# A change to a kernel

A Trainium2 kernel in raw Bass. Each change is traced through the code before it is run; then its result is given, and at the end why.

## The inputs

From the reference program:

~~~python
D_MODEL = 1024
BATCH = 1
SEQ = 1024
DEPTH = 1
DEC_BATCH = 8
DEC_SEQ = 4
PAST_LEN = 1024
PAGE_SIZE = 128
PLE_DIM = 256
GROUP_W = D_MODEL // 4
CONV_W = 3
POOL_WINDOWS = (2, 4, 8, 16)
POOL_GW = GROUP_W // len(POOL_WINDOWS)
POOL_BUF = max(POOL_WINDOWS) - 1
DSA_HEADS = 4
DSA_HD = GROUP_W // DSA_HEADS
IDX_HEADS = 8
IDX_HD = 64
IDX_SCALE = IDX_HEADS ** -0.5 * IDX_HD ** -0.5
TOPK_MAX = 256
DIFF_HEADS = 4
DIFF_VD = GROUP_W // DIFF_HEADS
DIFF_QD = DIFF_VD // 2
D_FF = 2816
Q_BLOCK = 128
EPS = 1e-6
SPLIT_SIZES = (GROUP_W, GROUP_W, GROUP_W,
               GROUP_W,
               DSA_HEADS * DSA_HD, DSA_HD, DSA_HD,
               IDX_HEADS * IDX_HD, IDX_HEADS, IDX_HD,
               DIFF_HEADS * 2 * DIFF_QD, DIFF_HEADS * 2 * DIFF_QD, DIFF_HEADS * DIFF_VD)
D_IN = sum(SPLIT_SIZES)
kernel_name = 'hymba_style_hybrid_decode_step'
~~~

The reference program's inputs, by name, type and shape:

~~~text
x_prompt: float32 [1, 1024, 1024]
x_sample: float32 [8, 4, 1024]
state_conv_a: float32 [1, 8, 2, 256]
state_pool: float32 [1, 8, 15, 256]
state_ffn: float32 [1, 8, 2, 2816]
cache_c_k: float32 [80, 1, 128, 64]
cache_c_v: float32 [80, 1, 128, 64]
cache_c_idx: float32 [80, 1, 128, 64]
cache_d_k: float32 [80, 1, 128, 4, 64]
cache_d_v: float32 [80, 1, 128, 4, 64]
page_table: int32 [8, 8]
p_prompt: float32 [1, 1, 1024, 256]
p_sample: float32 [1, 8, 4, 256]
norm_mix: float32 [1, 1024]
w_in: float32 [1, 1024, 2760]
conv_a: float32 [1, 3, 256]
pool_maps: float32 [1, 4, 64, 64]
pool_scale: float32 [1, 256]
diff_lambda: float32 [1, 4, 32]
diff_subln: float32 [1, 64]
w_out: float32 [1, 1024, 1024]
norm_ffn: float32 [1, 1024]
w_gate: float32 [1, 1024, 2816]
w_up: float32 [1, 1024, 2816]
conv_ffn: float32 [1, 3, 2816]
w_down: float32 [1, 2816, 1024]
norm_ple: float32 [1, 1024]
w_ple_gate: float32 [1, 1024, 1024]
w_ple: float32 [1, 256, 1024]
norm_final: float32 [1024]
~~~

## The kernel

This version passes the check below. Parts that the changes do not touch are left out, as marked.

~~~python
import math
from contextlib import ExitStack
import numpy as np
import concourse.bass as bass
from concourse import mybir
P = 128
D = 1024
KC = D // P
SEQ, DB, DT = 1024, 8, 4
NS = DB * DT
NT = SEQ + NS
TC = NT // 3
QT = SEQ // P
PAST, PAGE = 1024, 128
NPG = PAST // PAGE
NK = PAST + NS
# ... lines 17 to 20 left out
HD = 64
# ... lines 22 to 29 left out
KA, KB, QI, CQ, DK, DQ, CV, DV = 8, 9, 10, 14, 16, 18, 20, 21
# ... lines 31 to 37 left out
TILES = list(range(TOPK // P, QT))
SC_AT = {i: sum((j + 1) * P for j in TILES if j < i) for i in TILES}
SC_S = sum((j + 1) * P for j in TILES)
SC_N = SC_S + NK
NTOP = len(TILES) + 1
# ... lines 43 to 48 left out
    at, out = 0, {}
# ... lines 50 to 59 left out
def build(nc, d):
# ... lines 61 to 63 left out
    with ExitStack() as ctx:
        def sb(name, shape, dt=f32):
            return ctx.enter_context(nc.sbuf_tensor(name, shape, dt))
        def sem(name):
            return ctx.enter_context(nc.semaphore(name))
        arena_at = (nc.sbuf_base + 31) // 32 * 32
        arena = sb("arena", [P, 2 * KC * NT])
        xh = nc.alloc_sbuf_tensor_at("xh", [P, KC, NT], f32r, offset=arena_at)
        xl = nc.alloc_sbuf_tensor_at("xl", [P, KC, NT], f32r, offset=arena_at + 4 * KC * NT)
        taken = [0]
        def carve(n):
            taken[0] += n
            assert taken[0] <= 2 * KC * NT
            return arena[:, taken[0] - n:taken[0]]
        vtok = carve((QT + 1) * 384).rearrange("p (t f) -> p t f", f=384)
        SC = carve(SC_N)
        YF = carve(SC_N)
# ... lines 81 to 87 stand in the diff
        mx = carve(4)
        nm = carve(4)
        sm = carve(4)
        cf = carve(4)
# ... lines 92 to 98 left out
        Z = sb("Z", [P, NZ, NT])
# ... lines 100 to 102 left out
        pages = sb("pages", [P, 3 * 2 * KC * P])
# ... lines 104 to 108 left out
        ones = sb("ones", [P, P])
        ptab = sb("ptab", [1, DB * NPG], i32)
        TN = sb("TN", [P, 3, NT])
        small = sb("small", [P, 40])
        ps = [ctx.enter_context(nc.psum_tensor(f"ps{j}", [P, 4, 512], f32)) for j in range(2)]
        def c_(name, rows=P):
            at, n = CONST[name]
            return cst[0:rows, at:at + n]
# ... lines 117 to 119 left out
        class Chain:
            def __init__(self, eng, name):
                self.eng, self.sem, self.n = eng, sem(name), 0
# ... lines 123 to 138 left out
        w_lo = sem("w_lo_split")
        w_used = sem("w_used")
# ... lines 141 to 144 left out
        def split_lo(dve, n, slot):
            dve.wait_ge(w_hi, n + 1)
            nc.vector.tensor_tensor(wl[:, slot], wr[:, slot], wh[:, slot].bitcast(f32), ALU.subtract).then_inc(w_lo, 1)
        def three_pass(out, w_at, x_at, start, stop):
            for t, (w, x) in enumerate(((wh, xh), (wl, xh), (wh, xl))):
                last = nc.tensor.matmul(out, w_at(w), x_at(x), start=start and t == 0, stop=stop and t == 2)
            return last
# ... lines 152 to 159 stand in the diff
                self.rec = sem(name + "_rec")
            def act(self, act, ready):
                for k in range(KC):
# ... lines 163 to 166 left out
                    nc.scalar.activation(dst, self.src(k), ACT.Square).then_inc(self.sq, 1)
                act.wait_ge(self.stat, 1)
                nc.scalar.activation(small[:, 0:QT], bank(0)[:, 0:QT], ACT.Identity, bias=eps[:, :], scale=1.0 / D)
                nc.scalar.activation(small[0:NS, QT:QT + 1], bank(0)[0:NS, QT:QT + 1], ACT.Identity, bias=eps[0:NS, :],
                                     scale=1.0 / D).then_inc(self.std, 1)
                if self.split:
                    for k in range(KC):
                        act.wait_ge(self.xn, k + 1)
                        nc.scalar.activation(xh[:, k], TN[:, 1 + k % 2], ACT.Copy).then_inc(self.hi, 1)
            def dve(self, dve):
                for k in range(1, KC):
# ... lines 178 to 180 left out
                    nc.vector.tensor_tensor(TN[:, 0], TN[:, 0], TN[:, 1 + k % 2], ALU.add).then_inc(self.sum, 1)
                dve.wait_ge(self.rec, 1)
                for t in range(QT):
                    nc.vector.tensor_scalar(TN[:, 0, t * P:(t + 1) * P], c_("ident"), small[:, 10 + t:11 + t], None, ALU.mult)
                nc.vector.tensor_scalar(diag_s[:, :], c_("ident", NS)[:, 0:NS], small[0:NS, 10 + QT:11 + QT], None,
                                        ALU.mult).then_inc(self.diag, 1)
                dve.wait_ge(self.bcast, 1)
# ... lines 188 to 194 stand in the diff
                        nc.vector.tensor_tensor(xl[:, k], TN[:, 1 + k % 2], xh[:, k].bitcast(f32),
                                                ALU.subtract).then_inc(self.lo, 1)
            def pool(self, pool):
                pool.wait_ge(self.std, 1)
                nc.gpsimd.tensor_tensor(small[:, 10:10 + QT], small[:, 0:QT], neghalf[:, 0:QT], ALU.pow)
                nc.gpsimd.tensor_tensor(small[0:NS, 10 + QT:11 + QT], small[0:NS, QT:QT + 1], neghalf[0:NS, 0:1],
                                        ALU.pow).then_inc(self.rec, 1)
            def wait_row(self, dve, k):
                if self.split:
                    dve.wait_ge(self.lo, k - 1)
            def pe(self, pe):
                pe.wait_ge(self.sum, KC - 1)
                for t in range(QT + 1):
                    w = P if t < QT else NS
                    last = nc.tensor.matmul(bank(0)[0:w, t:t + 1], TN[:, 0, t * P:t * P + w], ones[:, 0:1],
                                            start=True, stop=True)
                last.then_inc(self.stat, 1)
                pe.wait_ge(self.diag, 1)
# ... lines 213 to 221 stand in the diff
        norm_mix = Norm("norm_mix", lambda k: Z[:, k], "g_mix")
        def project_pe(pe, n, slot, first):
            pe.wait_ge(w_lo, n + 1)
            if not first:
                pe.wait_ge(evac, n - 1)
            for c in range(3):
                for k in range(KC):
                    last = three_pass(ps[slot][:, c, 0:TC], lambda w: w[:, slot, k], lambda x: x[:, k, c * TC:(c + 1) * TC],
                                      k == 0, k == KC - 1)
            last.then_inc(w_used, 1)
        relu = TN[:, 0:2]
        CM = TN[:, 2, 0:SEQ]
        Pb = Z[:, QI:QI + 4].rearrange("p (a b) t -> p a b t", a=2)
        PT = Z[:, CV:CV + 2]
# ... lines 236 to 254 left out
        ITEMS = []
# ... lines 256 to 260 left out
        NI = len(ITEMS)
        PROMPT = ("diff", "dsa")
        FIRST_DSA = ITEMS.index(("dsa", 1, 0))
        def maps_of(n):
            return 1 if ITEMS[n][0] == "dsa" else 2
        def unit(n, m=0):
            return sum(maps_of(a) for a in range(n)) + m
        def tile_no(n):
            return sum(ITEMS[a][0] in PROMPT for a in range(n)) // 4
        def sample_no(n):
            return sum(ITEMS[a][0] not in PROMPT for a in range(n))
        def ends_tile(n):
            return ITEMS[n][0] in PROMPT and ITEMS[n][2] == 3
        qk_mm = sem("logits_product")
        row_max = sem("logits_masked")
        neg_max = sem("negated_maxima")
        exp_done = sem("exponentials")
        combined = sem("maps_combined")
        p_tr = sem("probs_transposed")
        p_cp = sem("probs_copied")
        pv_mm = sem("values_product")
        so_cp = sem("sample_output")
        ss_ready = sem("head_squares")
        head_rstd = sem("head_rstd")
# ... lines 285 to 290 stand in the diff
            for t in range(QT + 1):
                w = P if t < QT else NS
# ... lines 293 to 295 left out
                    last = nc.tensor.transpose(bank(6 + t % 2)[0:w, j * P:(j + 1) * P], Z[:, CV + j, t * P:t * P + w], c_("ident"))
                last.then_inc(v_tr, 1)
        PER_SAMPLE = len(IDX) // DB
        def pe_idx(pe):
            for u, (i, h) in enumerate(IDX):
                if u >= 2:
                    pe.wait_ge(idx_relu, u - 1)
                half = slice(HD * (h % 2), HD * (h % 2) + HD)
                keys = KA if h % 2 else KB
                S = (i + 1) * P
# ... lines 306 to 319 left out
        def pe_logits(pe, n):
            kind, i, h = ITEMS[n]
            for m in range(maps_of(n)):
# ... lines 323 to 326 left out
                if kind in PROMPT:
                    S = (i + 1) * P
# ... lines 329 to 333 left out
                    for a in range(0, S, 512):
                        w = min(512, S - a)
                        last = nc.tensor.matmul(out[:, a:a + w], Z[part, q, i * P:(i + 1) * P], Z[part, k, a:a + w],
# ... lines 337 to 346 stand in the diff
                    if m == 0:
                        pe.wait_ge(c_in[i % 2], 16 * 2 * NPG * (i // 2 + 1))
                    for half in range(1 if m else 2):
                        w = NS if m else 512
                        at = PAST * m + 512 * half
                        dst = out[0:32, half * 512:half * 512 + w]
                        for b in range(2):
                            keys = ka_new[0:HD, :] if m else dsa_pages(i, b)[0:HD, 4 * half:4 * half + 4, 0:P]
# ... lines 355 to 358 left out
        def pe_outputs(pe, n):
            kind, i, h = ITEMS[n]
            pe.wait_ge(p_cp, n + 1)
            pt = PT[:, n % 2]
            if kind in PROMPT:
                if h == 0 and tile_no(n) >= 2:
                    pe.wait_ge(o_cp, tile_no(n) - 1)
                v = P + HD * h if kind == "diff" else 0
                for b in range(i + 1):
                    last = nc.tensor.matmul(bank(6 + tile_no(n) % 2)[:, h * HD:(h + 1) * HD], pt[:, b * P:(b + 1) * P],
                                            vtok[:, b, v:v + HD], start=b == 0, stop=b == i)
            else:
                if (kind, i) == ("sdsa", 0):
                    pe.wait_ge(dmean, 1)
                for c in range(2):
# ... lines 374 to 380 stand in the diff
                            out, p = bank(5)[0:HD, c * 16:c * 16 + 16], pt[0:rows, g * 32 + c * 16:g * 32 + c * 16 + 16]
                        last = nc.tensor.matmul(out, v, p, start=g == 0, stop=g == NPG)
            last.then_inc(pv_mm, 1)
        def pe_transposes(pe, n):
            kind, i, h = ITEMS[n]
            pe.wait_ge(combined, n + 1)
            if n >= 1:
                pe.wait_ge(p_cp, n)
            if n >= 1 and ITEMS[n - 1][0] not in PROMPT:
                pe.wait_ge(so_cp, sample_no(n))
# ... lines 391 to 411 stand in the diff
                last.then_inc(o_tr, 1)
        def act_values(act):
            for t in range(QT + 1):
                w = P if t < QT else NS
                act.wait_ge(v_tr, t + 1)
                nc.scalar.activation(vtok[0:w, t], bank(6 + t % 2)[0:w, 0:384], ACT.Copy).then_inc(v_cp, 1)
        def act_idx(act):
            for u, (i, h) in enumerate(IDX):
                S = (i + 1) * P
# ... lines 421 to 423 left out
                nc.scalar.activation(relu[:, u % 2, 0:S], flat(u % 2)[:, 0:S], ACT.Relu, scale=IDX_SCALE).then_inc(idx_relu, 1)
                if u % (4 * PER_SAMPLE) == 4 * PER_SAMPLE - 1:
                    act_sidx(act, u // (4 * PER_SAMPLE))
        def act_lambda(act):
            act.wait_ge(lam_sum, 1)
            nc.scalar.activation(lamw[:, 2:4], lamw[:, 0:2], ACT.Exp).then_inc(lam_exp, 1)
        def act_maps(act):
            for c in range(2):
                act.wait_ge(maps_mm, c + 1)
                for a in range(3):
                    last = nc.scalar.activation(Z[:, GC + c, a * TC:(a + 1) * TC], bank(3 * c + a)[:, 0:TC], ACT.Copy,
                                                scale=p_("pool_scale")[:, c:c + 1])
# ... lines 436 to 444 stand in the diff
                    o = bank(5)[0:HD, 0:32].rearrange("p (b h t) -> p h b t", b=2, h=4)
                    for h in range(4):
# ... lines 447 to 468 stand in the diff
                        last = nc.scalar.activation(pt[:, b * P:b * P + w], bank(4 + b // 4)[:, 0:w], ACT.Copy)
                else:
                    nc.scalar.activation(pt[:, 0:NPG * 32], bank(4)[:, 0:NPG * 32], ACT.Copy)
                    last = nc.scalar.activation(pt[0:NS, NPG * 32:NPG * 32 + 32], bank(4)[0:NS, NPG * 32:NPG * 32 + 32], ACT.Copy)
# ... lines 473 to 481 stand in the diff
                    dst = Z[:, (PV if kind == "diff" else GH) + j, i * P:(i + 1) * P]
                    last = nc.scalar.activation(dst, src, ACT.Copy, scale=subln[:, :] if kind == "diff" else 1.0)
                last.then_inc(o_cp, 1)
        subln = sb("subln", [P, 1])
        def dve_idx(dve, link):
            for u, (i, h) in enumerate(IDX):
                at, S = SC_AT[i], (i + 1) * P
# ... lines 489 to 492 left out
                nc.vector.scalar_tensor_tensor(SC[:, at:at + S], relu[:, u % 2, 0:S], vtok[:, i, HD + h:HD + h + 1], before,
                                               ALU.mult, ALU.add).then_inc(idx_acc, 1)
# ... lines 495 to 498 left out
        def dve_conv(dve, link, c):
            n = 2 + SEQ + DB * 6
            U, T = scratch[:, 0:n], scratch[:, n:2 * n]
# ... lines 502 to 563 left out
        CNT, POS, SGN, KK, THI, CAND, GE, TLO, NEED, TMAG, THR, RANK, NBIAS = range(13)
        def col(a, j=None, rows=P):
            return tk[0:rows, a] if j is None else tk[0:rows, a, j:j + 1]
        def count(j, src, scalar, op, out):
            at, S, rows = scores(j)
# ... lines 569 to 574 left out
        def top_sign(dve, link, j, part):
            at, S, rows = scores(j)
# ... lines 577 to 593 left out
        signed = sem("magnitudes_set")
# ... lines 595 to 613 left out
        def top_take(dve, n):
            src, T, b = bit_of(n)
            return nc.vector.scalar_tensor_tensor(col(T), col(GE), float(2 ** b), col(T), ALU.mult, ALU.add)
        def top_candidate(dve, n):
            src, T, b = bit_of(n)
# ... lines 619 to 621 left out
        def top_counts(dve, n):
            src, T, b = bit_of(n)
            for t, j in enumerate(DVE_TOP):
                at, S, rows = scores(j)
# ... lines 626 to 629 left out
        def act_counts(act, n):
            src, T, b = bit_of(n)
            act.wait_ge(cand_set, bits_before(n) + 1)
            for t, j in enumerate(ACT_TOP):
                at, S, rows = scores(j)
# ... lines 635 to 637 left out
                nc.scalar.activation(act_junk[:, 0:S], src[:, at:at + S], ACT.Sign, bias=col(NBIAS, j),
                                     accum_out=col(CNT, j)).then_inc(act_counted, 1)
        def top_ties(dve, link, n):
            tiles = range(4) if n == TIES[0] else range(4, NTOP)
            for j in tiles:
                at, S, rows = scores(j)
# ... lines 644 to 656 left out
        def top_mask(dve, link, j):
            at, S, rows = scores(j)
# ... lines 659 to 666 left out
        def top_step(dve, link, n):
            if n == 0:
# ... lines 669 to 671 left out
                dve.wait_ge(signed, NTOP)
# ... lines 673 to 676 left out
                if n == min(MASKS):
                    top_thresholds(dve, link)
                top_mask(dve, link, MASKS[n])
# ... lines 680 to 687 stand in the diff
                src, top = flat(u % 2), mx[:, c + m:c + m + 1]
# ... lines 689 to 703 stand in the diff
            k = maps_of(n)
            if kind not in PROMPT:
# ... lines 706 to 708 left out
            nc.vector.tensor_scalar(nm[0:rows, c:c + k], mx[0:rows, c:c + k], -SCALE[kind], None, ALU.mult).then_inc(neg_max, 1)
        def sum_col(n):
            return 4 * (tile_no(n) % 2) + ITEMS[n][2]
        def dve_item(dve, chain, n):
# ... lines 713 to 716 left out
            S, c = (i + 1) * P, 2 * ((n - 1) % 2)
            if kind:
                dve.wait_ge(exp_done, n)
# ... lines 720 to 726 left out
            if kind == "diff":
                chain.until(inverse)
                ratio = chain.mark(nc.vector.scalar_tensor_tensor(cf[:, c + 1:c + 2], cf[:, c + 1:c + 2], sm[:, c:c + 1],
                                                                  small[:, 32:33], ALU.mult, ALU.mult))
            if last_bit:
                chain.until(compared)
# ... lines 733 to 757 stand in the diff
            tile = tile_no(n)
            dve.wait_ge(pv_mm, n + 1)
            if tile >= 1:
                dve.wait_ge(o_tr, tile)
            heads = lambda x: x.rearrange("p (h d) -> p h d", d=HD)
            o = heads(bank(6 + tile % 2)[:, 0:256])
            a = 4 * (tile % 2)
            inverse = rs4[:, a:a + 4].unsqueeze(2).to_broadcast([P, 4, HD])
            if kind == "diff":
                link(nc.vector.tensor_tensor(heads(ot), o, inverse, ALU.mult))
                link(nc.vector.tensor_tensor(osq, ot, ot, ALU.mult))
                link(nc.vector.tensor_reduce(rs4[:, 8:12], heads(osq), AX.X, ALU.add))
                nc.vector.tensor_scalar(rs4[:, 12:16], rs4[:, 8:12], 1.0 / HD, EPS, ALU.mult, ALU.add).then_inc(ss_ready, 1)
                dve.wait_ge(head_rstd, tile + 1)
                nc.vector.tensor_tensor(heads(yt), heads(ot), rs4[:, 16:20].unsqueeze(2).to_broadcast([P, 4, HD]),
                                        ALU.mult).then_inc(yt_ready, 1)
            else:
                nc.vector.tensor_tensor(heads(yt), o, inverse, ALU.mult).then_inc(yt_ready, 1)
        ex = Z[:, DV + 1]
# ... lines 777 to 790 stand in the diff
        so = Z[:, GH + 1, 512:1024].rearrange("p (b c) -> p b c", b=DB)
# ... lines 792 to 798 stand in the diff
        sidx_mm, sidx_relu, sscore_mm, sscored = sem("sidx_product"), sem("sidx_relu"), sem("sscore_product"), sem("sample_scored")
        dsq, dsum_mm, dmean, drstd, dy = sem("dhead_squares"), sem("dhead_sums"), sem("dhead_means"), sem("dhead_rstd"), sem("dhead_out")
        COLS = [(0, 512), (512, 512), (1024, NS)]
        def load_page(sp, dst, src_of, no, done):
            page = sp.value_load(ptab[0:1, bass.ds(no, 1)], min_val=0, max_val=d["c_pages"].shape[0] - 1)
            sp.dma_start(dst, src_of(bass.ds(page, 1))).then_inc(done, 16)
        def sp_idx_pages(sp):
            sp.wait_ge(pt_in, 16)
            sp.wait_ge(w_used, NZ)
            for b in range(DB):
                if b >= 2:
                    sp.wait_ge(sidx_mm, b - 1)
                for g in range(NPG):
                    load_page(sp, kring[:, b % 2, g], lambda i: d["c_pages"][i, :, 0:P].rearrange("o p c -> p (o c)"),
                              b * NPG + g, k_in[b % 2])
        def item_no(kind, i):
# ... lines 815 to 827 stand in the diff
                if j >= 2:
                    sp.wait_ge(pv_mm, item_no("sdsa", j - 2) + 1)
                for b in range(2):
                    for g in range(NPG):
                        load_page(sp, dsa_pages(j, b)[:, g], lambda i: d["c_pages"][i].rearrange("o p c -> p (o c)"),
                                  (2 * j + b) * NPG + g, c_in[j % 2])
        def act_sample_copies(act):
            act.wait_ge(zeroed, 1)
            act.wait_ge(outs_stored, 16 * 7)
            for h in range(IDXH):
                half = slice(HD * (h % 2), HD * (h % 2) + HD)
                last = nc.scalar.activation(qis[HD:P, :, h], samples(Z[half, QI + h // 2]), ACT.Copy)
            last.then_inc(copied, 1)
            for h in range(4):
                half = slice(HD * (h % 2), HD * (h % 2) + HD)
# ... lines 843 to 853 left out
            nc.scalar.activation(dk_new, Z[:, DK:DK + 2, SEQ:NT], ACT.Copy).then_inc(copied, 1)
# ... lines 855 to 858 left out
        def dve_wsel(dve, link):
            dve.wait_ge(wcol_mm, 1)
            for g in range(2):
                link(nc.vector.tensor_tensor_reduce(out=small[:, 20:28], in0=bank(7)[:, 8 * g:8 * g + 8], in1=c_("hsel"), scale=1.0,
                                                    scalar=0.0, op0=ALU.mult, op1=ALU.add, accum_out=wcol[:, g:g + 1]))
                nc.vector.tensor_scalar(wsel[:, g], c_(f"sel{g}"), wcol[:, g:g + 1], None, ALU.mult).then_inc(wsel_set, 1)
        def pe_sidx(pe, b):
            pe.wait_ge(k_in[b % 2], 16 * NPG * (b // 2 + 1))
            if b == 0:
                pe.wait_ge(copied, 1)
                pe.wait_ge(maps_cp, 2)
                pe.wait_ge(v_cp, QT + 1)
# ... lines 871 to 873 left out
            for j, (a, w) in enumerate(COLS):
                keys = kring[HD:P, b % 2].rearrange("p g c -> p (g c)")[:, a:a + w] if j < 2 else Z[HD:P, KA, SEQ:NT]
# ... lines 876 to 899 left out
        def dve_sdiff_sum(dve, chain):
            dve.wait_ge(so_cp, DB)
            O = so.rearrange("p b (c r) -> p c b r", c=2)
            o = od.rearrange("p (c b t) -> p c b t", c=2, t=DT)
            for h in range(4):
                c, half = h // 2, slice(HD * (h % 2), HD * (h % 2) + HD)
# ... lines 906 to 917 left out
        def pe_sdiff_tail(pe):
            pe.wait_ge(dsq, 1)
            nc.tensor.matmul(bank(5)[:, 0:64], c_("headones"), osqs, start=True, stop=True).then_inc(dsum_mm, 1)
        H = Z[:, 8:16]
        W_OUT = NZ
        W_FF = W_OUT + KC
        W_PLE = W_FF + 3 * FC
        W_PG = W_PLE + 2
# ... lines 926 to 933 left out
        y_hi_cp, y_lo_cp = sem("mixer_hi"), sem("mixer_lo")
# ... lines 935 to 944 left out
        ple_mm, ple_cp = sem("ple_product"), sem("ple_copied")
        s_gate, h_ple = sem("ple_gate"), sem("residual_ple")
# ... lines 947 to 954 stand in the diff
        def act_mixers(act):
            act.wait_ge(dy, 2)
            act.wait_ge(so_cp, sample_no(NI))
            act.wait_ge(o_cp, 2 * QT)
            for k in range(KC):
                nc.scalar.activation(xh[:, k], Z[:, k], ACT.Copy).then_inc(y_hi_cp, 1)
        def dve_mixers(dve):
            for k in range(KC):
                dve.wait_ge(y_hi_cp, k + 1)
                nc.vector.tensor_tensor(xl[:, k], Z[:, k], xh[:, k].bitcast(f32), ALU.subtract).then_inc(y_lo_cp, 1)
        def pool_reload(pool):
            pool.wait_ge(pv_mm, NI)
# ... lines 967 to 979 stand in the diff
                    if ready and c == 0:
                        pe.wait_ge(ready, k + 1)
                    last = three_pass(ps[slot][:, c, 0:TC], lambda w: w[:, slot, k], lambda x: x[:, k, c * TC:(c + 1) * TC],
                                      k == 0, k == KC - 1)
            return last
        def act_out(act):
            for m in range(KC):
                act.wait_ge(w_used, W_OUT + m + 1)
# ... lines 988 to 990 left out
        def dve_out(dve):
            for m in range(KC):
                dve.wait_ge(w_used, W_OUT + m + 1)
                dve.wait_ge(x_again[m], 16)
                nc.vector.tensor_tensor(by_bank(H[:, m]), by_bank(H[:, m]), ps[(W_OUT + m) % 2][:, 0:3, 0:TC], ALU.add).then_inc(h_out, 1)
# ... lines 996 to 1001 left out
        def used_before(n):
            return n + 1 - sum(1 for g in range(GROUPS) for half in range(2) if down_block(g) + half <= n)
        def pe_gate_up(pe, g):
            for f in (2 * g, 2 * g + 1):
                n = gate_block(f)
# ... lines 1007 to 1013 stand in the diff
                block_product(n + 1).then_inc(w_used, 1)
        def pe_down(pe, g):
            pe.wait_ge(a_lo, 2 * g + 2)
            for m in range(KC):
                n = down_block(g) + m // 4
                if m % 4 == 0:
                    pe.wait_ge(w_lo, n + 1)
# ... lines 1021 to 1029 left out
        def act_gate_up(act, g):
            for f in (2 * g, 2 * g + 1):
                n = gate_block(f)
                act.wait_ge(w_used, used_before(n))
# ... lines 1034 to 1043 left out
                act.wait_ge(w_used, used_before(n + 1))
# ... lines 1045 to 1049 left out
        def act_down(act, g):
            for half in range(2):
                act.wait_ge(d_mm, g * KC * 3 + 12 * (half + 1))
# ... lines 1053 to 1081 left out
        def dve_down(dve, g):
            for m in range(KC):
                for c in range(3):
# ... lines 1085 to 1089 left out
                    nc.vector.tensor_tensor(cols, cols, bank(3 + 4 * (v % 2))[:, 0:TC], ALU.add).then_inc(h_ffn, 1)
# ... lines 1091 to 1108 left out
        def pe_ple(pe):
            pe.wait_ge(p_lo, 2)
            pe.wait_ge(h_ffn, ALL_FF)
            for m in range(KC):
                n = W_PLE + m // 4
                pe.wait_ge(w_lo, n + 1)
# ... lines 1115 to 1123 left out
        def act_ple(act):
            for m in range(KC):
                for c in range(3):
                    v = 3 * m + c
                    act.wait_ge(ple_mm, v + 1)
                    nc.scalar.activation(PP[m][:, c * TC:(c + 1) * TC], bank(3 + 4 * (v % 2))[:, 0:TC], ACT.Copy).then_inc(ple_cp, 1)
# ... lines 1130 to 1141 stand in the diff
                if m + 2 < KC:
                    hi_next(act, W_PG + m + 2)
                if m >= 2:
                    act.wait_ge(h_ple, m - 1)
                nc.scalar.activation(by_bank(TN[:, 1 + m % 2]), ps[(W_PG + m) % 2][:, 0:3, 0:TC], ACT.Sigmoid).then_inc(s_gate, 1)
        def dve_ple_gate(dve, link):
            for m in range(KC):
# ... lines 1149 to 1152 left out
                nc.vector.tensor_tensor(H[:, m], H[:, m], TN[:, 1 + m % 2], ALU.add).then_inc(h_ple, 1)
# ... lines 1154 to 1156 left out
        def sp_store(sp):
            for k in range(KC):
                sp.wait_ge(norm_final.xn, k + 1)
                sp.dma_start(d["y"][k], TN[:, 1 + k % 2]).then_inc(y_rows[k % 2], 16)
        block = ctx.enter_context(nc.Block())
        @block.sync
        def _(sp):
            sp.dma_start(cst[:, :], d["consts"]).then_inc(s_const, 16)
            sp.dma_start(par[:, :], d["params"]).then_inc(s_const, 16)
            sp.dma_start(ptab[:, :], d["page_table"]).then_inc(pt_in, 16)
            for k in range(KC):
                sp.dma_start(Z[:, k], d["xT"][k]).then_inc(x_loaded[k], 16)
            for n in range(2):
                sp.dma_start(wr[:, n], d["weights"][n]).then_inc(w_raw[n], 16)
            def load_block(n, slot):
                sp.dma_start(wr[:, slot], d["weights"][bass.ds(n, 1)].rearrange("o p k m -> p (o k) m")).then_inc(w_raw[slot], 16)
            with sp.Fori(1, (NZ - 1) // 2) as j:
                for slot in range(2):
                    sp.wait_ge(w_lo, 2 * j + slot - 1)
                    load_block(2 * j + slot, slot)
            sp.wait_ge(w_lo, NZ - 2)
# ... lines 1178 to 1181 left out
            sp.wait_ge(pv_mm, NI)
            for n in (W_OUT, W_OUT + 1):
                load_block(n, n % 2)
            with sp.Fori((W_OUT + 1) // 2, NW // 2) as j:
                for n, slot in ((2 * j + 1, 1), (2 * j + 2, 0)):
                    sp.wait_ge(w_lo, n - 1)
# ... lines 1188 to 1192 left out
        def _(pool):
# ... lines 1194 to 1203 left out
            for dst, src in outs:
                pool.dma_start(dst, src).then_inc(outs_stored, 16)
# ... lines 1206 to 1220 left out
        def _(act):
            act.wait_ge(ones_set, 1)
            norm_mix.act(act, lambda e, k: e.wait_ge(x_loaded[k], 16))
            for n in range(2):
                split_hi(act, n, n, 1)
            def step(n, slot, load_no):
                act.wait_ge(w_used, n + 1)
                if type(n) is not int or n + 2 < NZ:
                    split_hi(act, n + 2, slot, load_no)
                nc.scalar.activation(z_slot(n), ps[slot][:, 0:3, 0:TC], ACT.Copy).then_inc(evac, 1)
# ... lines 1231 to 1237 left out
            act_values(act)
            act_lambda(act)
# ... lines 1240 to 1246 stand in the diff
            act_mixers(act)
            for n in (W_OUT, W_OUT + 1):
                hi_next(act, n)
            act_out(act)
            norm_ffn.act(act, lambda e, k: e.wait_ge(h_out, k + 1))
# ... lines 1252 to 1258 left out
            norm_ple.act(act, lambda e, k: e.wait_ge(h_ffn, ALL_FF))
# ... lines 1260 to 1263 left out
        def _(dve):
            nc.vector.memset(eps[:, :], EPS)
            nc.vector.memset(neghalf[:, :], -0.5)
            nc.vector.memset(ones[:, :], 1.0).then_inc(ones_set, 1)
# ... lines 1268 to 1283 left out
            dve.wait_ge(v_cp, QT + 1)
            nc.vector.memset(ex[:, 0:768], 0.0).then_inc(zeroed, 1)
            dve.wait_ge(masks_set, 2)
            nc.vector.tensor_scalar(CP, CM[:, SEQ - P:SEQ], BIG, None, ALU.add)
            link(nc.vector.tensor_scalar(newcp, c_("newmask"), BIG, None, ALU.add))
            dve_lambda(dve, link)
            dve_wsel(dve, link)
# ... lines 1291 to 1297 stand in the diff
                if n == TAIL + 2:
                    dve_sdiff_out(dve)
# ... lines 1300 to 1312 left out
            for half in range(2):
                split_lo(dve, W_PG + half, (W_PG + half) % 2)
            dve_ple_gate(dve, link)
            norm_final.dve(dve)
        @block.tensor
# ... lines 1318 to 1326 stand in the diff
            project_pe(pe, NZ - 1, (NZ - 1) % 2, False)
            pe.wait_ge(evac, NZ)
            pe_values(pe)
            pe_maps(pe)
            pe.wait_ge(masks_set, 2)
            pe.wait_ge(v_cp, QT + 1)
            pe_wcol(pe)
            pe.wait_ge(maps_cp, 2)
# ... lines 1335 to 1347 stand in the diff
                    pe_gate_up(pe, g + 1)
                pe_down(pe, g)
            norm_ple.pe(pe)
# ... lines 1351 to 1378 left out
        at, n = CONST[name]
# ... lines 1380 to 1414 left out
        at, n = PARAM[name]
# ... lines 1416 to 1433 left out
def kernel(**inputs):
# ... lines 1435 to 1446 left out
    d_pages = _np.concatenate([dkT, dv.reshape(n_phys, PAGE, 256)], axis=2)
# ... lines 1448 to 1484 left out
~~~

## The check

Each version is built for the chip and then run in the instruction-level simulator with its race detector on. The run must end, and the outputs must be finite and agree with the reference within bounds. A version can fail by a data race, a semaphore race, a deadlock, NaN or inf, wrong values, a read of memory that it has not written, or a refusal by the build. The simulator fills memory that was never written with NaN and refuses most reads of bytes that still belong to an earlier tile.

## Change 1, to the kernel above

~~~diff
--- before.py
+++ after.py
@@ -81,7 +81,9 @@
         YY = YF.bitcast(u16)
         y_hi, y_lo = YY[:, 0:SC_N], YY[:, SC_N:2 * SC_N]
         kring = carve(2 * NPG * PAGE).rearrange("p (s g c) -> p s g c", s=2, c=PAGE)
+        comb_at = taken[0] - 2 * NPG * PAGE
         qis = carve(IDXH * NS).rearrange("p (b h t) -> p b h t", b=DB, h=IDXH)
+        comb = arena[:, comb_at:comb_at + 2 * NT].rearrange("p (a t) -> p a t", a=2)
         wsel = carve(2 * NS).rearrange("p (g t) -> p g t", g=2)
         wcol = carve(2)
         tk = carve(13 * NTOP).rearrange("p (a j) -> p a j", j=NTOP)
@@ -152,8 +154,9 @@
         def bank(j):
             return ps[j // 4][:, j % 4]
         class Norm:
-            def __init__(self, name, src, gain, split=True):
+            def __init__(self, name, src, gain, split=True, pair=1):
                 self.src, self.gain, self.split = src, p_(gain), split
+                self.factors = ps[pair][:, :, :].rearrange("p a b -> p (a b)")[:, 0:NT]
                 self.sq, self.sum, self.stat = sem(name + "_squares"), sem(name + "_sums"), sem(name + "_stat")
                 self.std, self.diag, self.bcast = sem(name + "_std"), sem(name + "_diag"), sem(name + "_bcast")
                 self.xn, self.hi, self.lo = sem(name + "_scaled"), sem(name + "_hi"), sem(name + "_lo")
@@ -188,7 +191,7 @@
                 for k in range(KC):
                     if k >= 2:
                         self.wait_row(dve, k)
-                    nc.vector.scalar_tensor_tensor(TN[:, 1 + k % 2], self.src(k), self.gain[:, k:k + 1], rstd_bc,
+                    nc.vector.scalar_tensor_tensor(TN[:, 1 + k % 2], self.src(k), self.gain[:, k:k + 1], self.factors,
                                                    ALU.mult, ALU.mult).then_inc(self.xn, 1)
                     if self.split:
                         dve.wait_ge(self.hi, k + 1)
@@ -213,9 +216,8 @@
                 for t in range(QT + 1):
                     w = P if t < QT else NS
                     rhs = TN[:, 0, t * P:(t + 1) * P] if t < QT else diag_s[:, :]
-                    last = nc.tensor.matmul(rstd_bc[:, t * P:t * P + w], ones[0:w, :], rhs, start=True, stop=True)
+                    last = nc.tensor.matmul(self.factors[:, t * P:t * P + w], ones[0:w, :], rhs, start=True, stop=True)
                 last.then_inc(self.bcast, 1)
-        rstd_bc = ps[1][:, :, :].rearrange("p a b -> p (a b)")[:, 0:NT]
         diag_s = sb("diag_s", [NS, NS])
         eps = sb("eps", [P, 1])
         neghalf = sb("neghalf", [P, QT])
@@ -285,6 +287,10 @@
         yt_ready = sem("tile_output")
         o_tr = sem("tile_transposed")
         o_cp = sem("tile_stored")
+        def logits(n, m=0):
+            return Pb[:, n % 2, m if n < FIRST_DSA else n // 2 % 2]
+        def probs(n):
+            return comb[:, n % 2] if n < FIRST_DSA else logits(n)
         def flat(pair, rows=slice(0, P)):
             return ps[pair // 2][rows, 2 * (pair % 2):2 * (pair % 2) + 2].rearrange("p a b -> p (a b)")
         def pe_values(pe):
@@ -337,10 +343,10 @@
                                                 start=True, stop=True)
                 elif kind == "sdiff":
                     if m == 0:
-                        pe.wait_ge(d_in[i % 2], 16 * NPG * (i // 2 + 1))
+                        pe.wait_ge(d_in, 16 * NPG * (i + 1))
                     for half in range(1 if m else 2):
                         for c in range(2):
-                            keys = dk_new[:, c] if m else diff_pages(i, half)[:, :, c * P:(c + 1) * P]
+                            keys = dk_new[:, c] if m else diff_pages(half)[:, :, c * P:(c + 1) * P]
                             w = NS if m else 512
                             last = nc.tensor.matmul(out[0:32, half * 512:half * 512 + w], qdz[:, c, i], keys, start=c == 0, stop=c == 1)
                 else:
@@ -374,7 +380,7 @@
                     for g in range(NPG + 1):
                         rows = P if g < NPG else NS
                         if kind == "sdiff":
-                            v = diff_pages(i, g // 4)[:, g % 4, 256 + c * P:256 + (c + 1) * P] if g < NPG else vtok[0:NS, QT, P + c * P:P + (c + 1) * P]
+                            v = diff_pages(g // 4)[:, g % 4, 256 + c * P:256 + (c + 1) * P] if g < NPG else vtok[0:NS, QT, P + c * P:P + (c + 1) * P]
                             out, p = bank(5)[:, c * 32:c * 32 + 32], pt[0:rows, g * 32:g * 32 + 32]
                         else:
                             v = dsa_pages(i, c)[:, g, P:P + HD] if g < NPG else vtok[0:NS, QT, 0:HD]
@@ -391,21 +397,21 @@
             if kind in PROMPT:
                 for b in range(i + 1):
                     last = nc.tensor.transpose(bank(4 + b // 4)[:, (b % 4) * P:(b % 4 + 1) * P],
-                                               Pb[:, n % 2, 0, b * P:(b + 1) * P], c_("ident"))
+                                               probs(n)[:, b * P:(b + 1) * P], c_("ident"))
             else:
                 for g in range(NPG + 1):
                     w = P if g < NPG else NS
-                    last = nc.tensor.transpose(bank(4)[0:w, g * 32:g * 32 + 32], Pb[0:32, n % 2, 0, g * P:g * P + w], c_("ident", 32)[:, 0:32])
+                    last = nc.tensor.transpose(bank(4)[0:w, g * 32:g * 32 + 32], probs(n)[0:32, g * P:g * P + w], c_("ident", 32)[:, 0:32])
             last.then_inc(p_tr, 1)
         def pe_item(pe, n):
             if n < NI:
                 pe_logits(pe, n)
+            if 0 <= n - 3 < NI:
+                pe_outputs(pe, n - 3)
             if 0 <= n - 2 < NI:
-                pe_outputs(pe, n - 2)
-            if 0 <= n - 1 < NI:
-                pe_transposes(pe, n - 1)
-            if 0 <= n - 4 < NI and ends_tile(n - 4):
-                tile = tile_no(n - 4)
+                pe_transposes(pe, n - 2)
+            if 0 <= n - 5 < NI and ends_tile(n - 5):
+                tile = tile_no(n - 5)
                 pe.wait_ge(yt_ready, tile + 1)
                 for j in range(2):
                     last = nc.tensor.transpose(bank(6 + tile % 2)[:, 256 + j * P:256 + (j + 1) * P], yt[:, j * P:(j + 1) * P], c_("ident"))
@@ -436,9 +442,19 @@
                 last.then_inc(maps_cp, 1)
         SCALE = {"diff": DIFF_SCALE, "sdiff": DIFF_SCALE, "dsa": DSA_SCALE, "sdsa": DSA_SCALE}
         def act_item(act, n):
-            if 0 <= n - 2 < NI and ITEMS[n - 2][0] not in PROMPT:
-                kind, i, h = ITEMS[n - 2]
-                act.wait_ge(pv_mm, n - 1)
+            if n < NI:
+                kind, i, h = ITEMS[n]
+                act.wait_ge(neg_max, n + 1)
+                prompt = kind in PROMPT
+                rows, S = (P, (i + 1) * P) if prompt else (32, NK)
+                for m in range(maps_of(n) if prompt else 1):
+                    col = 2 * (n % 2) + m
+                    p = logits(n, m)[0:rows, 0:S]
+                    last = nc.scalar.activation(p, p, ACT.Exp, bias=nm[0:rows, col:col + 1], scale=SCALE[kind], accum_out=sm[0:rows, col:col + 1])
+                last.then_inc(exp_done, 1)
+            if 0 <= n - 3 < NI and ITEMS[n - 3][0] not in PROMPT:
+                kind, i, h = ITEMS[n - 3]
+                act.wait_ge(pv_mm, n - 2)
                 if kind == "sdiff":
                     last = nc.scalar.activation(so[:, i], bank(5)[:, 0:64], ACT.Copy)
                 else:
@@ -447,22 +463,12 @@
                         half = slice(HD * (h % 2), HD * (h % 2) + HD)
                         last = nc.scalar.activation(samples(Z[half, GH + h // 2])[:, 2 * i:2 * i + 2], o[:, h], ACT.Copy)
                 last.then_inc(so_cp, 1)
-            if n < NI:
-                kind, i, h = ITEMS[n]
-                act.wait_ge(neg_max, n + 1)
-                prompt = kind in PROMPT
-                rows, S = (P, (i + 1) * P) if prompt else (32, NK)
-                for m in range(maps_of(n) if prompt else 1):
-                    col = 2 * (n % 2) + m
-                    p = Pb[0:rows, n % 2, m, 0:S]
-                    last = nc.scalar.activation(p, p, ACT.Exp, bias=nm[0:rows, col:col + 1], scale=SCALE[kind], accum_out=sm[0:rows, col:col + 1])
-                last.then_inc(exp_done, 1)
-            if 0 <= n - 1 < NI:
-                kind, i, h = ITEMS[n - 1]
-                act.wait_ge(p_tr, n)
-                if n - 1 >= 2:
-                    act.wait_ge(pv_mm, n - 2)
-                pt = PT[:, (n - 1) % 2]
+            if 0 <= n - 2 < NI:
+                kind, i, h = ITEMS[n - 2]
+                act.wait_ge(p_tr, n - 1)
+                if n - 2 >= 2:
+                    act.wait_ge(pv_mm, n - 3)
+                pt = PT[:, n % 2]
                 if kind in PROMPT:
                     for b in range(0, i + 1, 4):
                         w = min(4, i + 1 - b) * P
@@ -473,9 +479,9 @@
                 last.then_inc(p_cp, 1)
             if bit_of(n):
                 act_counts(act, n)
-            if 0 <= n - 4 < NI and ends_tile(n - 4):
-                kind, i, h = ITEMS[n - 4]
-                tile = tile_no(n - 4)
+            if 0 <= n - 5 < NI and ends_tile(n - 5):
+                kind, i, h = ITEMS[n - 5]
+                tile = tile_no(n - 5)
                 act.wait_ge(o_tr, tile + 1)
                 for j in range(2):
                     src = bank(6 + tile % 2)[:, 256 + j * P:256 + (j + 1) * P]
@@ -680,8 +686,8 @@
         def dve_maxima(dve, link, n):
             kind, i, h = ITEMS[n]
             c = 2 * (n % 2)
-            if n >= 2:
-                dve.wait_ge(p_tr, n - 1)
+            if n >= FIRST_DSA + 4:
+                dve.wait_ge(p_tr, n - 3)
             for m in range(maps_of(n)):
                 u = unit(n, m)
                 dve.wait_ge(qk_mm, u + 1)
@@ -689,15 +695,15 @@
                 if kind in PROMPT:
                     S = (i + 1) * P
                     mask = causal(i) if kind == "diff" or i not in TILES else SC[:, SC_AT[i]:SC_AT[i] + S]
-                    last = nc.vector.tensor_tensor_reduce(out=Pb[:, n % 2, m, 0:S], in0=src[:, 0:S], in1=mask, scale=1.0,
+                    last = nc.vector.tensor_tensor_reduce(out=logits(n, m)[:, 0:S], in0=src[:, 0:S], in1=mask, scale=1.0,
                                                           scalar=-3e38, op0=ALU.add, op1=ALU.max, accum_out=top)
                 elif m == 1 and kind == "sdiff":
-                    last = nc.vector.tensor_tensor_reduce(out=Pb[0:32, n % 2, 0, PAST:NK], in0=src[0:32, 0:NS],
+                    last = nc.vector.tensor_tensor_reduce(out=logits(n)[0:32, PAST:NK], in0=src[0:32, 0:NS],
                                                           in1=c_("dmask", NS)[:, i * NS:(i + 1) * NS], scale=1.0,
                                                           scalar=-3e38, op0=ALU.add, op1=ALU.max, accum_out=top[0:32])
                 else:
                     at, w = (PAST, NS) if m else (0, PAST)
-                    last = nc.vector.tensor_scalar(Pb[0:32, n % 2, 0, at:at + w], src[0:32, 0:w], 0.0, -3e38, ALU.add, ALU.max,
+                    last = nc.vector.tensor_scalar(logits(n)[0:32, at:at + w], src[0:32, 0:w], 0.0, -3e38, ALU.add, ALU.max,
                                                    accum_out=top[0:32])
                 last.then_inc(row_max, 1)
             dve.wait_ge(row_max, unit(n) + maps_of(n))
@@ -733,25 +739,29 @@
                 taken_bit = chain.mark(top_take(dve, n - 1))
             if kind == "diff":
                 chain.until(ratio)
-                p0, p1 = (Pb[:, (n - 1) % 2, m, 0:S] for m in range(2))
-                nc.vector.scalar_tensor_tensor(p0, p1, cf[:, c + 1:c + 2], p0, ALU.mult, ALU.add).then_inc(combined, 1)
+                if n - 1 >= 2:
+                    dve.wait_ge(p_tr, n - 2)
+                nc.vector.scalar_tensor_tensor(probs(n - 1)[:, 0:S], logits(n - 1, 1)[:, 0:S], cf[:, c + 1:c + 2],
+                                               logits(n - 1, 0)[:, 0:S], ALU.mult, ALU.add).then_inc(combined, 1)
             elif kind == "dsa":
                 a = sum_col(n - 1)
                 nc.vector.reciprocal(rs4[:, a:a + 1], sm[:, c:c + 1]).then_inc(combined, 1)
             elif kind:
-                k, p = cf[0:32, c:c + 1], Pb[0:32, (n - 1) % 2, 0, 0:NK]
+                k = cf[0:32, c:c + 1]
                 link(nc.vector.reciprocal(k, sm[0:32, c:c + 1]))
                 if kind == "sdiff":
                     link(nc.vector.tensor_tensor(k, k, small[0:32, 33:34], ALU.mult))
-                nc.vector.tensor_scalar(p, p, k, None, ALU.mult).then_inc(combined, 1)
+                    if n - 1 >= 2:
+                        dve.wait_ge(p_tr, n - 2)
+                nc.vector.tensor_scalar(probs(n - 1)[0:32, 0:NK], logits(n - 1)[0:32, 0:NK], k, None, ALU.mult).then_inc(combined, 1)
             if last_bit:
                 chain.until(taken_bit)
             if bit_of(n):
                 link(top_candidate(dve, n))
                 top_bias(dve)
                 top_counts(dve, n)
-            if 0 <= n - 3 < NI and ends_tile(n - 3):
-                dve_tile_output(dve, link, n - 3)
+            if 0 <= n - 4 < NI and ends_tile(n - 4):
+                dve_tile_output(dve, link, n - 4)
             top_step(dve, link, n)
         def dve_tile_output(dve, link, n):
             kind, i, h = ITEMS[n]
@@ -777,14 +787,10 @@
         qcz = ex[0:HD, 0:256].rearrange("p (b r) -> p b r", r=32)
         qdz = ex[:, 256:768].rearrange("p (c b r) -> p c b r", c=2, r=32)
         ka_new, dk_new = ex[:, 768:800], ex[:, 800:864].rearrange("p (c t) -> p c t", c=2)
-        kflat = kring.rearrange("p s g c -> p (s g c)")
-        def diff_page(b, g):
-            at = (b % 2) * NPG * 512 + g * 512
-            return pages[:, at:at + 512] if at < 6144 else kflat[:, at - 6144:at - 6144 + 512]
-        def diff_pages(b, half):
-            at = (b % 2) * NPG * 512 + half * 2048
-            x = pages[:, at:at + 2048] if at < 6144 else kflat[:, 0:2048]
-            return x.rearrange("p (g c) -> p g c", c=512)
+        def diff_page(g):
+            return pages[:, g * 512:g * 512 + 512]
+        def diff_pages(half):
+            return pages[:, half * 2048:half * 2048 + 2048].rearrange("p (g c) -> p g c", c=512)
         def dsa_pages(j, b):
             at = ((j % 2) * 2 + b) * NPG * 192
             return pages[:, at:at + NPG * 192].rearrange("p (g c) -> p g c", c=192)
@@ -792,7 +798,7 @@
         od, osqs, omean, orstd = (Z[:, GH, 512 + 64 * a:576 + 64 * a] for a in range(4))
         srelu = PT
         k_in = [sem("idx_pages0"), sem("idx_pages1")]
-        d_in = [sem("diff_pages0"), sem("diff_pages1")]
+        d_in = sem("diff_pages")
         c_in = [sem("dsa_pages0"), sem("dsa_pages1")]
         pt_in = sem("page_table_loaded")
         zeroed, copied, wcol_mm, wsel_set = sem("sample_zeroed"), sem("sample_copied"), sem("wcol_product"), sem("wsel_set")
@@ -815,13 +821,10 @@
             return ITEMS.index((kind, i, 0))
         def sp_diff_pages(sp):
             for b in range(DB):
-                if b == 1:
-                    sp.wait_ge(sidx_mm, DB)
-                    sp.wait_ge(signed, NTOP)
-                if b >= 2:
-                    sp.wait_ge(pv_mm, item_no("sdiff", b - 2) + 1)
+                if b:
+                    sp.wait_ge(pv_mm, item_no("sdiff", b - 1) + 1)
                 for g in range(NPG):
-                    load_page(sp, diff_page(b, g), lambda i: d["d_pages"][i].rearrange("o p c -> p (o c)"), b * NPG + g, d_in[b % 2])
+                    load_page(sp, diff_page(g), lambda i: d["d_pages"][i].rearrange("o p c -> p (o c)"), b * NPG + g, d_in)
         def sp_dsa_pages(sp):
             sp.wait_ge(pv_mm, item_no("sdiff", DB - 1) + 1)
             for j in range(DB // 2):
@@ -947,8 +950,8 @@
         mix_stored = sem("mixer_state_stored")
         y_rows = [sem("y_row0"), sem("y_row1")]
         PP = [Z[:, s] for s in (0, 1, 4, 5, 18, 19, 20, 21)]
-        norm_ffn = Norm("norm_ffn", lambda k: H[:, k], "g_ffn")
-        norm_ple = Norm("norm_ple", lambda k: H[:, k], "g_ple")
+        norm_ffn = Norm("norm_ffn", lambda k: H[:, k], "g_ffn", pair=0)
+        norm_ple = Norm("norm_ple", lambda k: H[:, k], "g_ple", pair=0)
         norm_final = Norm("norm_final", lambda k: H[:, k], "g_final", split=False)
         def hi_next(act, n, load_no=None):
             split_hi(act, n, n % 2, n // 2 + 1 if load_no is None else load_no)
@@ -967,13 +970,12 @@
             for k in range(KC):
                 pool.dma_start(H[:, k], d["xT"][k]).then_inc(x_again[k], 16)
         def pe_out(pe):
-            pe.wait_ge(y_lo_cp, KC)
             for m in range(KC):
                 n = W_OUT + m
                 pe.wait_ge(w_lo, n + 1)
                 if m >= 2:
                     pe.wait_ge(h_out, m - 1)
-                block_product(n).then_inc(w_used, 1)
+                block_product(n, pe, None if m else y_lo_cp).then_inc(w_used, 1)
         def block_product(n, pe=None, ready=None):
             slot = n % 2
             for k, c in [(k, c) for k in range(KC) for c in range(3)] if ready else [(k, c) for c in range(3) for k in range(KC)]:
@@ -1007,7 +1009,7 @@
                 pe.wait_ge(w_lo, n + 1)
                 if f:
                     pe.wait_ge(g_cp, f)
-                block_product(n).then_inc(w_used, 1)
+                block_product(n, pe, None if f else norm_ffn.lo).then_inc(w_used, 1)
                 pe.wait_ge(w_lo, n + 2)
                 if f:
                     pe.wait_ge(act_mul, f)
@@ -1130,12 +1132,11 @@
                 if m % 4 == 3:
                     hi_next(act, W_PLE + m // 4 + 2)
         def pe_ple_gate(pe):
-            pe.wait_ge(norm_ple.lo, KC)
             for m in range(KC):
                 pe.wait_ge(w_lo, W_PG + m + 1)
                 if m >= 2:
                     pe.wait_ge(s_gate, m - 1)
-                block_product(W_PG + m).then_inc(w_used, 1)
+                block_product(W_PG + m, pe, None if m else norm_ple.lo).then_inc(w_used, 1)
         def act_ple_gate(act):
             for m in range(KC):
                 act.wait_ge(w_used, used_before(W_PLE - 1) + m + 1)
@@ -1240,7 +1241,7 @@
             act_sample_copies(act)
             act_maps(act)
             act_idx(act)
-            for n in range(NI + 5):
+            for n in range(NI + 6):
                 act_item(act, n)
                 if n == TAIL + 1:
                     act_sdiff_tail(act)
@@ -1291,7 +1292,7 @@
             link(nc.vector.memset(tk[:, :, :], 0.0))
             dve_idx(dve, link)
             dve_sscore(dve)
-            for n in range(NI + 5):
+            for n in range(NI + 6):
                 dve_item(dve, chain, n)
                 if n == TAIL:
                     dve_sdiff_sum(dve, chain)
@@ -1318,9 +1319,9 @@
         def _(pe):
             pe.wait_ge(ones_set, 1)
             norm_mix.pe(pe)
-            pe.wait_ge(norm_mix.lo, KC)
             for n in range(2):
-                project_pe(pe, n, n, True)
+                pe.wait_ge(w_lo, n + 1)
+                block_product(n, pe, None if n else norm_mix.lo).then_inc(w_used, 1)
             with pe.Fori(1, (NZ - 1) // 2) as j:
                 for slot in range(2):
                     project_pe(pe, 2 * j + slot, slot, False)
@@ -1335,13 +1336,12 @@
             pe_idx(pe)
             pe_sscore(pe)
             pe.wait_ge(sscored, 1)
-            for n in range(NI + 5):
+            for n in range(NI + 6):
                 if n == TAIL + 1:
                     pe_sdiff_tail(pe)
                 pe_item(pe, n)
             pe_out(pe)
             norm_ffn.pe(pe)
-            pe.wait_ge(norm_ffn.lo, KC)
             pe_gate_up(pe, 0)
             for g in range(GROUPS):
                 if g + 1 < GROUPS:
~~~

### Trace

1. Hunks in order.
- Arena: adds `comb`, 2*NT words starting at `kring`.
- `Norm`: takes `pair`; `rstd_bc` becomes `self.factors`.
- `logits(n, m)` and `probs(n)` helpers.
- sdiff: one page buffer and one semaphore, `d_in`.
- `pe_item`: outputs at n-3, transposes at n-2, tile transposes at n-5.
- `act_item`: exponentials first, sample copies at n-3, probability copies at n-2, tile copies at n-5.
- `dve_maxima`: the `p_tr` wait now starts at FIRST_DSA+4.
- `dve_item`: combine writes `probs`, with a new `p_tr` wait; tile output at n-4.
- SP: waits on `sidx_mm` and `signed` go.
- `norm_ffn` and `norm_ple` get pair 0.
- `block_product` gets a per-k `ready` in the first block of mixer-out, of the gates and of the PLE gate, and in block 0.
- Loops run to NI+6.

2. Does `comb` destroy live data? `kring` is 2*8*128 = 2048 words and `comb` is 2112, so it covers `kring` and 64 of the 256 words of `qis`. Both feed `pe_sidx`. `dve_sscore(dve)` precedes the item loop, and its inside is left out. PE also holds `pe.wait_ge(sscored, 1)` before its items. First combine is in `dve_item(1)`, which waits `exp_done`, reachable only through logits that PE issues after `sscored`. That closes the PE readers. `comb` needs no new SBUF. Whether a left-out top-k scratch lies in `kring` is not visible.

3. Rotation of `comb`: combine of item n-1 waits `p_tr >= n-2`, so item n-3 has been transposed, the last reader of `comb[(n-1)%2]`. At n=3: item 2 waits 1, item 0 read. Items 0 and 1 need none. `probs` is complete before reading, since PE waits `combined, n+1`. Columns 0:S or 0:NK=1056 are written before exactly those are read. Closed.

4. Rotation of `Pb` before FIRST_DSA = F. Item n writes `Pb[n%2]`; its last readers are the combine of n-2, a DVE instruction of `dve_item(n-1)`. The old `p_tr` wait is gone. At n=2, combine(0) reads the slot and maxima(2) writes it later on the same queue. Of the semaphores in between, `qk_mm` and older `row_max` do not prove combine(0) complete. Is this a race? It is read first, write second. The Trainium skill's Vector page says the next op, if held, does not start until the pipe empties, and that its stale-data warning is for read-after-write. A later write likely does not overtake an earlier read. `wait_row` in `Norm` does take a self-wait in a similar place, so some doubt about the detector remains. The earlier ACT write of the slot is ordered by `exp_done`.

5. From F on: slot `(n%2, n//2%2)`, four slots. F to F+3 take four different ones, last read by combines up to that of F-1, which is in `dve_item(F)` before maxima(F+1). F+4 reuses F's slot and waits `p_tr >= F+1`, item F transposed. sdsa's two maps share one slot with columns 0:1024 and 1024:1056. Closed.

6. ACT and PT: item n-2 goes to `PT[:, n%2]`, same parity. It waits `pv_mm >= n-3`, so item n-4, the previous user, has been multiplied. `sm` columns: exp(n) waits `neg_max n+1`, a DVE op issued after combine(n-2). `nm`: `dve_item(n+1)` waited `exp_done n+1` before maxima(n+2). Closed.

7. Banks 4 and 5: PE outputs(n-3) waits `p_cp >= n-2`, so item n-3's transposes have been copied before bank 5 is written. Transposes(n-2) then wait `p_cp >= n-2` and, after a sample, `so_cp`. ACT makes that copy in `act_item(n)` after exp(n), whose logits PE issued first in the same `pe_item`. No cycle.

8. Banks 6 and 7: a tile ending at item e is multiplied in `pe_item(e+3)`, normalised in `dve_item(e+4)` and transposed in `pe_item(e+5)`. Tile t+2 starts at e+5 or later, so its output is at `pe_item(e+8)` and waits `o_cp`. The last e, at most NI-1, needs trip NI+4, and the loop reaches NI+5. Closed.

9. Single sdiff buffer. SP loads b+1 after `pv_mm` of sdiff b, issued in `pe_item(s+3)`. PE wants b+1 in its logits, so a cycle needs samples fewer than 4 items apart. ITEMS is left out. `d_in` counts 128 per b, and the next 128 start only after the previous were consumed, so no mixed increments. The highest is 1024. Pages use words 0:4096, where b=0 was already loaded without the removed waits; the removed waits guarded the upper half and `kring`.

10. TAIL is left out and unchanged. DVE's `dve_sdiff_sum` waits `so_cp, DB` after `dve_item(TAIL)`. With last sdiff s, the copy now sits in `act_item(s+3)` behind exp(s+3), which needs `dve_item(s+3)`. So TAIL below s+3 would lock; nothing printed gives the value. `pe_sdiff_tail` writes bank 5 with `dsq` as its wait; at that point item TAIL-2 was last transposed, which is earlier than TAIL-1 before. Open, but not shown faulty.

11. Norm pairs. The unrolled loops need NZ odd, so W_OUT, W_FF = NZ+8 and W_PG are odd too: first block into ps[1]. Factors for ffn and ple are in ps[0] banks 0-2 (512+512+32 columns). DVE reads ps[0] while PE writes ps[1]; the following block writes ps[0] only after k=7 waited `lo` 8. Bank 0 statistics are read by ACT before `std`, then `rec` and `diag` gate the broadcast. Down and PLE products use banks 3 and 7, disjoint from these.

12. `norm_mix` keeps pair 1, block 0 writes ps[0], block 1 follows after `lo` 8. `block_product` has three open groups in three separate banks. `lo` k+1 implies `hi` k+1, so both xh and xl are ready. For `pe_out`, `y_hi_cp` follows `o_cp` 16 and all `so_cp`, so ps[1] has been read out. The helper defined later in `build` exists when the block body runs.

13. Weighing: no certain fault follows from printed lines. The riskiest new access is the `Pb` write of maxima(n) after combine(n-2). The unseen TAIL, ITEMS spacing and top-k scratch leave a moderate risk, of deadlock mainly. The forecast is a pass.

Verdict before the run: it passes the check (chance of passing: 66 in 100).

### Result

The version passed the check.

## Why change 1 passed

A near version failed with a data race:

~~~text
PsumBankConflict: PSUM bank conflict (core 0): PE WRITE(ps1) and the earlier DVE READ(ps1) both use PSUM bank 4, partitions 0-31, and nothing orders them: the earlier instruction is DVE instruction #1174 and engine PE is only synchronized with DVE instructions through #1173.
[cut]
~~~

From that version to this one:

~~~diff
--- before.py
+++ after.py
@@ -155,6 +155,7 @@
             return ps[j // 4][:, j % 4]
         class Norm:
-            def __init__(self, name, src, gain, split=True):
+            def __init__(self, name, src, gain, split=True, pair=1):
                 self.src, self.gain, self.split = src, p_(gain), split
+                self.factors = ps[pair][:, :, :].rearrange("p a b -> p (a b)")[:, 0:NT]
                 self.sq, self.sum, self.stat = sem(name + "_squares"), sem(name + "_sums"), sem(name + "_stat")
                 self.std, self.diag, self.bcast = sem(name + "_std"), sem(name + "_diag"), sem(name + "_bcast")
@@ -191,5 +192,5 @@
                     if k >= 2:
                         self.wait_row(dve, k)
-                    nc.vector.scalar_tensor_tensor(TN[:, 1 + k % 2], self.src(k), self.gain[:, k:k + 1], rstd_bc,
+                    nc.vector.scalar_tensor_tensor(TN[:, 1 + k % 2], self.src(k), self.gain[:, k:k + 1], self.factors,
                                                    ALU.mult, ALU.mult).then_inc(self.xn, 1)
                     if self.split:
@@ -216,7 +217,6 @@
                     w = P if t < QT else NS
                     rhs = TN[:, 0, t * P:(t + 1) * P] if t < QT else diag_s[:, :]
-                    last = nc.tensor.matmul(rstd_bc[:, t * P:t * P + w], ones[0:w, :], rhs, start=True, stop=True)
+                    last = nc.tensor.matmul(self.factors[:, t * P:t * P + w], ones[0:w, :], rhs, start=True, stop=True)
                 last.then_inc(self.bcast, 1)
-        rstd_bc = ps[1][:, :, :].rearrange("p a b -> p (a b)")[:, 0:NT]
         diag_s = sb("diag_s", [NS, NS])
         eps = sb("eps", [P, 1])
@@ -951,6 +951,6 @@
         y_rows = [sem("y_row0"), sem("y_row1")]
         PP = [Z[:, s] for s in (0, 1, 4, 5, 18, 19, 20, 21)]
-        norm_ffn = Norm("norm_ffn", lambda k: H[:, k], "g_ffn")
-        norm_ple = Norm("norm_ple", lambda k: H[:, k], "g_ple")
+        norm_ffn = Norm("norm_ffn", lambda k: H[:, k], "g_ffn", pair=0)
+        norm_ple = Norm("norm_ple", lambda k: H[:, k], "g_ple", pair=0)
         norm_final = Norm("norm_final", lambda k: H[:, k], "g_final", split=False)
         def hi_next(act, n, load_no=None):
~~~

The easiest place to break is the first matmul block after `norm_ffn`. `block_product(n, pe, None if f else norm_ffn.lo)` lets PE start once `lo` is 1, while DVE still has seven `scalar_tensor_tensor` reads of the factors to make. `NZ`, `NZ + 8` and `W_PG` are odd, so this block writes `ps[1]`, banks 4 to 6 (`gate_block` is left out; `gate_block(0)` is likely `W_FF`).

`pair=0` puts the factors in `ps[0]`, banks 0 to 2. The next block writes `ps[0]`, but PE issues it after the k=7 `pe.wait_ge(ready, k + 1)`, when `lo` is 8 and every factor read is done.

The near version kept `rstd_bc` in `ps[1]` for every norm. Its message names bank 4, a PE write and DVE read #1174, with PE ordered through #1173. Likely #1173 is a `self.lo` subtract and #1174 the next row's factor read; the message does not say which norm.

The rule, from the code and message: a wait on `lo` orders PE after that subtract and the DVE instructions before it, not after the factor reads of later rows. The Trainium skill's PSUM page adds that a TensorE write and a VectorE read in one bank and quadrant collide. `norm_mix` may keep pair 1 because block 0 writes `ps[0]`.

The trace in hindsight. Step 11 decided it: odd first block in `ps[1]`, factors in `ps[0]`, and `lo` 8 before `ps[0]` is written again. Step 12 covers `norm_mix` the same way. Step 13 ranked the `Pb` write as riskiest instead, although the near version shows the norm pair is where it broke. The pass settles, for the simulator, the sample spacing of step 9, the `TAIL` question of step 10 and the possible top-k scratch of step 2. Those three rested partly on left-out lines; nothing there is shown for a chip (not run).

To carry over. When a consumer's wait for all rows is changed to a wait per row, list every PSUM bank the producer still reads for later rows, and check by slot parity that the consumer's first block writes other banks.
